# SSM layer, windowed attention with sinks and two gated feed-forward layers

A Trainium2 kernel in raw Bass, and a series of changes to it. Each change is traced through the code, then its result is given.

The kernel runs a two-layer trunk: a state-space layer computed in `BATCHES` = 8 batches of `GB` = 8 groups, a GLU projection and a feed-forward layer, then windowed attention with sinks and a second feed-forward layer. In the state-space loop Pool builds the read vectors and turn factors, DVE builds the injections and states, PE transposes and multiplies, ACT evacuates PSUM and applies the gelu, and SP places the lag blocks of `k_lag` into the Toeplitz buffer `k_toep`. The later projections split weights and activations into a high and a low part and add three products per block in PSUM. Double or triple slots such as `k_toep[:, b % 2]`, `turn[:, b % 2]` and `read[:, b % 3]` let batches overlap. Named semaphores order the engines, and the `step` helpers of Pool and DVE make an engine wait for its own earlier instructions.

## The inputs

The reference program's inputs, by name, type and shape:

~~~text
x: float32 [1, 512, 1024]
meta_tokens: float32 [16, 1024]
ln_mix: float32 [2, 1024]
ln_ffn: float32 [2, 1024]
ssm_lam_re: float32 [1, 64, 64]
ssm_lam_im: float32 [1, 64, 64]
ssm_log_dt: float32 [1, 64]
ssm_b_re: float32 [1, 64, 64, 16]
ssm_b_im: float32 [1, 64, 64, 16]
ssm_c_re: float32 [1, 64, 16, 64]
ssm_c_im: float32 [1, 64, 16, 64]
ssm_d: float32 [1, 1024]
ssm_w_glu_a: float32 [1, 1024, 1024]
ssm_w_glu_b: float32 [1, 1024, 1024]
attn_w_qkv: float32 [1, 1024, 1536]
attn_b_qkv: float32 [1, 1536]
attn_sinks: float32 [1, 16]
attn_w_o: float32 [1, 1024, 1024]
attn_b_o: float32 [1, 1024]
ffn_w_gate: float32 [2, 1024, 2816]
ffn_w_up: float32 [2, 1024, 2816]
ffn_w_down: float32 [2, 2816, 1024]
ln_f: float32 [1024]
~~~

## The kernel

This version passes the check below. Parts that the changes do not touch are left out, as marked.

~~~python
import math
from contextlib import ExitStack
import concourse.bass as bass
from concourse import mybir
F32 = mybir.dt.float32
F32R = mybir.dt.float32r
ALU = mybir.AluOpType
ACT = mybir.ActivationFunctionType
AX_X = mybir.AxisListType.X
P = 128
D = 1024
KB = D // P
SEQ, META = 512, 16
L = SEQ + META
HALF = L // 2
EPS = 1e-5
GROUPS, GROUP, STATE = 64, 16, 64
T = P // GROUP
C = L // T
CS = C - 1
PAIRS = GROUPS // 2
BATCHES = 8
TA = 8
PB = PAIRS // BATCHES
GB = 2 * PB
LOG2E = 1.0 / math.log(2.0)
ROUND = 1.5 * 2.0 ** 23
TWO_PI_HIGH = 6.28125
TWO_PI_LOW = 2 * math.pi - TWO_PI_HIGH
PI_BELOW = 3.1415925
LAM_NAMES = ("lam_bar_re", "lam_bar_im", "w_re", "w_im", "decay", "turn_re", "turn_im")
HEADS, KV_HEADS, HD = 16, 4, 64
HPK = HEADS // KV_HEADS
CHUNK = 64
QB = 2 * CHUNK
BLOCKS = SEQ // QB
BAND = 2 * CHUNK
WIN = META + BAND
WINDOWS = SEQ // CHUNK - 1
HALVES = ((0, 0), (0, 1), (1, 0), (1, 1))
STEPS = KV_HEADS * BLOCKS
WO_STEPS = (13, 15)
QUERY_STEPS = (0, 2, 4, 6, 8, 10)
SCALE = 1.0 / math.sqrt(HD)
FF = -(-8 * D // (3 * 256)) * 256
FB = FF // P
DOWN_TILES = ((0, 6), (6, 6), (12, 5), (17, 5))
QUAD_GLU, N_GLU = 0, 4
QUAD_UP = (4, 28)
N_UP = FB // 2
QUAD_DOWN = (QUAD_UP[0] + N_UP, QUAD_UP[1] + N_UP)
N_DOWN = 4
QUAD_KV = QUAD_DOWN[0] + 2 * N_DOWN
QUAD_Q = QUAD_KV + 1
QUAD_WO = QUAD_Q + 2
assert QUAD_WO + 2 == QUAD_UP[1]
LAST_BLOCK = 4 * (QUAD_DOWN[1] + 2 * N_DOWN) - 1
VEC = {"ln_ffn0": 0, "ln_mix1": 8, "ln_ffn1": 16, "ln_f": 24, "b_o": 32, "b_qkv": 40}
VECS = 52
def trunk(nc, x, meta_tokens, ln_mix, ln_ffn, lam_re, lam_im, log_dt, b_re, b_im, c_re, c_im,
# ... lines 61 to 63 left out
    with ctx:
        def sb(name, shape, dt=F32, scope=ctx):
            return scope.enter_context(nc.sbuf_tensor(name, shape, dt))
        def sem(name):
            return ctx.enter_context(nc.semaphore(name))
# ... lines 69 to 81 left out
        q_bias = sb("q_bias", [P, KB])
        sink_row = sb("sink_row", [P, HEADS])
        mean_sq = sb("mean_sq", [P, 8])
        rstd = sb("rstd", [P, 8])
        banks = ctx.enter_context(nc.psum_tensor("banks", [P, 8, 512], F32))
        y_dram = nc.dram_tensor("y_dram", (BATCHES, T, GROUP, GB, C), F32, kind="Internal").ap()
        k_dram = nc.dram_tensor("k_dram", (BATCHES, GROUP, 2, PB, 2 * T - 1, GROUP), F32, kind="Internal").ap()
        early = ExitStack()
        row = {k: sb("row_" + k, [PAIRS, P], scope=early) for k in ("lam_re", "lam_im", "decay_arg", "angle")}
        cols_in = sb("cols_in", [P, 4, PAIRS], scope=early)
        col = {k: sb("col_" + k, [P, PAIRS], scope=early) for k in (
            "turns", "abs_angle", "sin", "cos", "mag", "t0", "t1", "t2", "t3", "lr1")}
        two = sb("two", [P, PAIRS], scope=early)
# ... lines 95 to 191 left out
        res_t, res_copied, u_normed, u_tr, u_copied = sem("res_t"), sem("res_copied"), sem("u_normed"), sem("u_tr"), sem("u_copied")
        inj_ready, inj_tr, inj_copied = sem("inj_ready"), sem("inj_tr"), sem("inj_copied")
        turn_ready, read_ready, raw_c_copied = sem("turn_ready"), sem("read_ready"), sem("raw_c_copied")
        v_ready, v_taken, k_ready, k_copied, toep_cleared = sem("v_ready"), sem("v_taken"), sem("k_ready"), sem("k_copied"), sem("toep_cleared")
        k_ready_d, state_ready, y_ready, gelu_ready, y_placed, y_stored, bbar_placed = sem("k_ready_d"), sem("state_ready"), sem("y_ready"), sem("gelu_ready"), sem("y_placed"), sem("y_stored"), sem("bbar_placed")
        gt_rounded, gt_split, pairs_cleared = sem("gt_rounded"), sem("gt_split"), sem("pairs_cleared")
        fine_ready, powers_ready, k_stored, zeros_stored = sem("fine_ready"), sem("powers_ready"), sem("k_stored"), sem("zeros_stored")
        kv_scaled, kv_ready, v_meta_ready, v_tr, v_rows_ready = sem("kv_scaled"), sem("kv_ready"), sem("v_meta_ready"), sem("v_tr"), sem("v_rows_ready")
        q_scaled, q_ready, scores_ready, shifted, prob_ready = sem("q_scaled"), sem("q_ready"), sem("scores_ready"), sem("shifted"), sem("prob_ready")
        prob_scaled, prob_tr, prob_t_ready = sem("prob_scaled"), sem("prob_tr"), sem("prob_t_ready")
        o_ready, o_rounded, o_split = sem("o_ready"), sem("o_rounded"), sem("o_split")
        scaled_ready, out_tr, out_copied = sem("scaled_ready"), sem("out_tr"), sem("out_copied")
        sem_debug = sem("sem_debug")
        block = ctx.enter_context(nc.Block())
        def halves(n):
            return [(0, HALF), (HALF, HALF)] if n == L else [(META, SEQ)]
        def bank_view(first, n):
            return banks[:, first:first + 2, 0:HALF] if n == L else banks[:, first, 0:SEQ]
        def cols(ap, n):
            return ap.rearrange("p (h c) -> p h c", h=2) if n == L else ap[:, META:L]
        def norm_tiles(n):
            return (88, 6, 0) if n == L else (128, 4, META)
        def rows(ap, m, a=0, e=L):
            return ap[:, m, a:e] if isinstance(m, int) else ap[:, bass.ds(m, 1), a:e].rearrange("p o c -> p (o c)")
        def gain_of(name, m):
            return vecs[:, VEC[name] + m:VEC[name] + m + 1] if isinstance(m, int) else vecs[:, bass.ds(m + VEC[name], 1)]
        def rstd_banks(n):
            return banks[:, 6:8, 0:HALF] if n == L else banks[:, 7, :]
        def scores_of(s):
            b0 = 2 + 2 * (s % 2)
            return banks[:, b0:b0 + 2, 0:2 * WIN].rearrange("p h (c k) -> p h c k", c=2)
        def meta_of(s):
            return banks[0:4 * META, 2 + 2 * (s % 2), 2 * WIN:2 * WIN + P]
        def heads_out(o, s):
            kv, b = s // BLOCKS, s % BLOCKS
            return o[:, 2 * kv:2 * kv + 2, b * QB:(b + 1) * QB].rearrange("p j (c q) -> p c j q", c=2)
        def dump(sp):
            if debug is not None:
                sp.wait_ge(gt_split, BATCHES)
                if stop >= 1:
                    sp.wait_ge(sq_added, {1: KB, 2: 2 * KB, 3: 3 * KB}[stop])
# ... lines 233 to 236 left out
                if stop == 0:
                    sp.dma_start(debug["u"], u_state[:]).then_inc(sem_debug, 16)
                    sp.dma_start(debug["residual"], residual[:]).then_inc(sem_debug, 16)
                    sp.wait_ge(sem_debug, 48)
# ... lines 241 to 243 left out
        def _(sp):
            def load_tile(quad, tile, src, rows=KB, wait=True):
                if wait:
                    sp.wait_ge(w_split, 4 * quad + 2 * tile - 2)
                sp.dma_start(raw[:, tile, 0:rows, :], src).then_inc(raw_loaded[tile], 16)
            def by_rows(w):
                return w.rearrange("(k p) n -> p k n", p=P)
            def place_lags(b):
                sp.wait_ge(k_ready_d, b + 1)
                for j in range(2):
                    sp.dma_start(k_dram[b, :, j, :, T - 1:, :].rearrange("q r t c -> q r (t c)"),
                                 k_lag[j * GROUP:(j + 1) * GROUP].rearrange("q r t c -> q r (t c)")).then_inc(k_stored, 16)
                if b == 0:
                    sp.wait_ge(zeros_stored, 16)
                if b >= 2:
                    sp.wait_ge(y_ready, b - 1)
                sp.wait_ge(k_stored, 32 * (b + 1))
                for s in range(T):
                    sp.dma_start(
                        k_toep[(T - 1 - s) * GROUP:(T - s) * GROUP, b % 2],
                        k_dram[b, :, :, :, T - 1 - s:2 * T - 1 - s, :].rearrange("q j r t c -> q (j r) (t c)"),
                    ).then_inc(toep_placed, 16)
            sp.dma_start(row["lam_re"][:], lam_re.rearrange("o (r j) n -> (o r) (j n)", j=2)).then_inc(rows_loaded, 16)
            sp.dma_start(row["lam_im"][:], lam_im.rearrange("o (r j) n -> (o r) (j n)", j=2)).then_inc(rows_loaded, 16)
            sp.dma_start(dt_log[:], log_dt.rearrange("o (r j) -> (o r) j", j=2)).then_inc(rows_loaded, 16)
            xv = x.rearrange("o (c s) d -> (o c) s d", s=T)
            mv = meta_tokens.rearrange("(c s) d -> c s d", s=T)
            for i in range(4):
# ... lines 272 to 286 left out
            sp.dma_start(sink_row[:], sinks[0:1, :].to_broadcast([P, HEADS])).then_inc(consts_loaded, 16)
            for name, v, n in (("ln_ffn0", ln_ffn[0], KB), ("ln_mix1", ln_mix[1], KB), ("ln_ffn1", ln_ffn[1], KB),
                               ("ln_f", ln_f, KB), ("b_o", b_o[0], KB), ("b_qkv", b_qkv[0], 12)):
                sp.dma_start(vecs_row[VEC[name]:VEC[name] + n, :], v.rearrange("(k p) -> k p", p=P)).then_inc(consts_loaded, 16)
            for i in range(N_GLU):
                if i == 1:
                    sp.wait_ge(toep_cleared, 1)
                    sp.dma_start(k_dram.rearrange("b q j r t c -> (b q j r) (t c)")[:, 0:(T - 1) * GROUP].rearrange("(p m) n -> p m n", p=P),
                                 k_toep[:, 0, 0:BATCHES, 0:(T - 1) * GROUP]).then_inc(zeros_stored, 16)
                    place_lags(0)
                    for b in range(BATCHES):
                        if b + 1 < BATCHES:
                            place_lags(b + 1)
                if stop <= 0:
                    continue
                load_tile(i, 0, by_rows(w_glu_b[0])[:, :, 2 * P * i:2 * P * (i + 1)], wait=i > 0)
                load_tile(i, 1, by_rows(w_glu_a[0])[:, :, 2 * P * i:2 * P * (i + 1)], wait=i > 0)
            if stop <= 1:
                if stop == 1:
# ... lines 306 to 343 left out
        def _(pool):
            steps = [0]
            def step(ins):
                ins.then_inc(pool_step, 1)
                steps[0] += 1
                pool.wait_ge(pool_step, steps[0])
            nc.gpsimd.memset(ones[:], 1.0)
            nc.gpsimd.memset(neg_half[:], -0.5)
# ... lines 352 to 354 left out
            nc.gpsimd.affine_select(out=ident[:], in_=ident[:], compare_op=ALU.not_equal, fill=1.0, base=0,
                                    pattern=[[-1, P]], channel_multiplier=1).then_inc(consts_made, 1)
            pool.wait_ge(dt_arg, 1)
            nc.gpsimd.tensor_tensor(dt_row[:], two[0:PAIRS, 0:2], dt_log2[:], ALU.pow).then_inc(dt_ready, 1)
            pool.wait_ge(mag_arg, 1)
            nc.gpsimd.tensor_tensor(col["mag"][:], two[:], cols_in[:, 2], ALU.pow).then_inc(mag_ready, 1)
            pool.wait_ge(mean_ready0, 1)
            nc.gpsimd.tensor_tensor(rstd[0:C, 0:T], mean_sq[0:C, 0:T], neg_half[0:C, 0:T], ALU.pow).then_inc(rstd0, 1)
            def cmul(dr, di, ar, ai, br, bi, t0, t1):
                nc.gpsimd.tensor_tensor(dr, ar, br, ALU.mult)
                nc.gpsimd.tensor_tensor(t0, ai, bi, ALU.mult)
                nc.gpsimd.tensor_tensor(di, ar, bi, ALU.mult)
                step(nc.gpsimd.tensor_tensor(t1, ai, br, ALU.mult))
                nc.gpsimd.tensor_tensor(dr, dr, t0, ALU.subtract)
                step(nc.gpsimd.tensor_tensor(di, di, t1, ALU.add))
            pool.wait_ge(fine_ready, 1)
            for tab, first in ((coarse, fine[:, :, :, TA]),):
                nc.gpsimd.memset(tab[:, 0, :, 0:1], 1.0)
# ... lines 373 to 379 left out
                         table_t[:, 0, :, 0:k], table_t[:, 1, :, 0:k])
                    k *= 2
            def turns(b):
                pr = slice(b * PB, (b + 1) * PB)
                if b >= 2:
                    pool.wait_ge(state_ready, b - 1)
                if b >= 1:
                    pool.wait_ge(turn_ready, b)
                shape = [P, PB, TA, TA]
                fr, fi = (fine[:, i, pr, 0:TA].unsqueeze(2).to_broadcast(shape) for i in range(2))
                gr, gi = (coarse[:, i, pr, 0:TA].unsqueeze(3).to_broadcast(shape) for i in range(2))
                tr, ti = (turn[:, b % 2, i, :, 0:TA * TA].rearrange("p r (a f) -> p r a f", f=TA) for i in range(2))
                nc.gpsimd.tensor_tensor(tr, gr, fr, ALU.mult)
                nc.gpsimd.tensor_tensor(turn_t[:, 0], gi, fi, ALU.mult)
                nc.gpsimd.tensor_tensor(ti, gr, fi, ALU.mult)
                step(nc.gpsimd.tensor_tensor(turn_t[:, 1], gi, fr, ALU.mult))
                nc.gpsimd.tensor_copy(turn[:, b % 2, 0, :, TA * TA], coarse[:, 0, pr, TA])
                nc.gpsimd.tensor_copy(turn[:, b % 2, 1, :, TA * TA], coarse[:, 1, pr, TA])
                nc.gpsimd.tensor_tensor(tr, tr, turn_t[:, 0], ALU.subtract)
                nc.gpsimd.tensor_tensor(ti, ti, turn_t[:, 1], ALU.add).then_inc(turn_ready, 1)
            def reads(b):
                pr = slice(b * PB, (b + 1) * PB)
                if b >= 3:
                    pool.wait_ge(y_ready, b - 2)
                rr, ri = read[:, b % 3, 0], read[:, b % 3, 1]
                cr = nat["c_re"][:, pr, :].unsqueeze(2)
                ci = nat["neg_c_im"][:, pr, :].unsqueeze(2)
                shape = [P, PB, T, GROUP]
                lr = powr[:, 0, 1:T + 1, pr].rearrange("p t r -> p r t").unsqueeze(3).to_broadcast(shape)
                li = powr[:, 1, 1:T + 1, pr].rearrange("p t r -> p r t").unsqueeze(3).to_broadcast(shape)
                crb, cib = cr.to_broadcast(shape), ci.to_broadcast(shape)
                nc.gpsimd.tensor_copy(rr[:, :, 0, :], nat["c_re"][:, pr, :])
                nc.gpsimd.tensor_copy(ri[:, :, 0, :], nat["neg_c_im"][:, pr, :])
                nc.gpsimd.tensor_tensor(rr[:, :, 1:, :], crb, lr, ALU.mult)
                step(nc.gpsimd.tensor_tensor(read_t[:], cib, li, ALU.mult))
                nc.gpsimd.tensor_tensor(rr[:, :, 1:, :], rr[:, :, 1:, :], read_t[:], ALU.add)
                step(nc.gpsimd.tensor_tensor(ri[:, :, 1:, :], cib, lr, ALU.mult))
                step(nc.gpsimd.tensor_tensor(read_t[:], crb, li, ALU.mult))
                nc.gpsimd.tensor_tensor(ri[:, :, 1:, :], ri[:, :, 1:, :], read_t[:], ALU.subtract).then_inc(read_ready, 1)
            pool.wait_ge(nat_copied, 4)
            nc.gpsimd.memset(k_toep[:, 0], 0.0).then_inc(toep_cleared, 1)
            pool.wait_ge(powers_ready, 1)
            reads(0)
            pool.wait_ge(nat_ready, 1)
            turns(0)
            for b in range(1, BATCHES):
                turns(b)
                reads(b)
            if stop <= 1:
                return
            def norm(index, n):
                tt, nt, _ = norm_tiles(n)
                pool.wait_ge(mean_taken, index + 1)
                nc.gpsimd.tensor_tensor(rstd[0:tt, 0:nt], mean_sq[0:tt, 0:nt], neg_half[0:tt, 0:nt],
                                        ALU.pow).then_inc(rstd_ready, 1)
            def feed_forward(layer, n, it0):
                a, e = (0, L) if n == L else (META, L)
                with pool.Fori(0, N_UP, 1) as i:
                    for j in range(2):
                        pool.wait_ge(gate_ready, 2 * i + (2 * it0 + j + 1))
                        nc.gpsimd.tensor_tensor(gate[:, j, a:e], gate[:, j, a:e], rstd_row[:, a:e], ALU.mult).then_inc(gate_scaled, 1)
            norm(0, L)
# ... lines 442 to 444 left out
            norm(1, L)
            pool.wait_ge(w_used, 4 * QUAD_KV)
            step(nc.gpsimd.memset(v_meta_t[:], 0.0))
            pool.wait_ge(kv_ready, 4)
            for i in range(4):
                ins = nc.gpsimd.tensor_copy(v_meta_t[:, :, i, i * META:(i + 1) * META], v_t[:, :, 0:META])
# ... lines 451 to 457 left out
        def _(act):
            def round_weights(quad, off, wait=True):
                quad, off = quad + off // 4, off % 4
                slot, j = off // 2, off % 2
                act.wait_ge(raw_loaded[slot], 16 * (quad + 1))
                if wait:
                    act.wait_ge(w_used, 4 * quad + off - 1)
                nc.scalar.copy(w_high[:, j], raw[:, slot, :, j * P:(j + 1) * P]).then_inc(w_rounded, 1)
# ... lines 466 to 475 left out
            for i in range(5):
# ... lines 477 to 483 left out
                for h in range(2 * i - 2, 2 * i):
                    if i >= 1:
                        act.wait_ge(u_tr, h + 1)
                        b0 = 2 * (h % 2)
                        nc.scalar.copy(u_state[:, 8 * h:8 * h + 8, :].rearrange("p (h g) c -> p h (g c)", h=2),
                                       banks[:, b0:b0 + 2, 0:4 * C]).then_inc(u_copied, 1)
            act.wait_ge(vecs_t, 1)
# ... lines 491 to 493 left out
            def front(b):
                act.wait_ge(inj_tr, b + 1)
                if b >= 1:
                    act.wait_ge(v_ready, b)
                nc.scalar.copy(inj_T[:].rearrange("p r i n -> p (r i n)").rearrange("p (h n) -> p h n", h=2),
                               banks[:, 0:2, :]).then_inc(inj_copied, 1)
            def lags(b):
                act.wait_ge(k_ready, b + 1)
                if b >= 1:
                    act.wait_ge(k_stored, 32 * b)
                nc.scalar.copy(k_lag[:].rearrange("q r t c -> q (r t c)"), banks[0:2 * GROUP, 4 + b % 2, :]).then_inc(k_copied, 1)
            def gelu(b):
                act.wait_ge(y_ready, b + 1)
                if b >= 2:
                    act.wait_ge(y_stored, 16 * (b - 1))
                nc.scalar.activation(y_act[:, b % 2].rearrange("p (r j) c -> p j r c", j=2),
                                     banks[:, 6:8, 0:4 * C].rearrange("p j (r c) -> p j r c", r=PB),
                                     ACT.Gelu_apprx_tanh).then_inc(gelu_ready, 1)
            def store_outputs(b):
                act.wait_ge(gelu_ready, b + 1)
                nc.scalar.dma_start(y_dram[b].rearrange("s q g c -> (s q) (g c)"),
                                    y_act[:, b % 2].rearrange("p g c -> p (g c)")).then_inc(y_stored, 16)
            def load_outputs(b):
                act.wait_ge(y_stored, 16 * (b + 1))
                if b >= 2:
                    act.wait_ge(gt_split, b - 1)
                for g in range(GB):
                    nc.scalar.dma_start(y_feat[g * GROUP:(g + 1) * GROUP, b % 2],
                                        y_dram[b, :, :, g, :].rearrange("s q c -> q s c")).then_inc(y_placed, 16)
            def round_input(b):
                act.wait_ge(y_placed, 16 * GB * (b + 1))
                nc.scalar.copy(glu_high[:, b], y_feat[:, b % 2].rearrange("p s c -> p (s c)")).then_inc(gt_rounded, 1)
            front(0)
            lags(0)
            for b in range(BATCHES):
                if b + 1 < BATCHES:
                    front(b + 1)
                    if b >= 1:
                        load_outputs(b - 1)
                    lags(b + 1)
                else:
                    load_outputs(b - 1)
                if b >= 1:
                    round_input(b - 1)
                gelu(b)
                store_outputs(b)
            load_outputs(BATCHES - 1)
            round_input(BATCHES - 1)
            if stop <= 0:
                return
            round_weights(0, 0, wait=False)
            round_weights(0, 1, wait=False)
            def updated(k, m, n, gain):
                act.wait_ge(added, k + 1)
                act.wait_ge(sq_added, k)
                a, e = (0, L) if n == L else (META, L)
                if gain != "ln_f":
                    nc.scalar.mul(rows(x_high, m, a, e), rows(residual, m, a, e), gain_of(gain, m)).then_inc(x_rounded, 1)
                nc.scalar.activation(square[:, a:e], rows(residual, m, a, e), ACT.Square).then_inc(squared, 1)
            def gated(quad, it, func, n):
                for j in range(2):
                    act.wait_ge(w_used, 4 * quad + j + 1)
                    if it > 0:
                        act.wait_ge(up_taken, 2 * it - 1 + j)
                    nc.scalar.activation(cols(gate[:, j], n), bank_view(2 * j, n), func).then_inc(gate_ready, 1)
                    round_weights(quad, 2 + j)
                for j in range(2):
                    round_weights(quad, 4 + j)
            for i in range(N_GLU):
                gated(QUAD_GLU + i, i, ACT.Sigmoid, L)
                for j in range(2):
                    updated(2 * i + j, 2 * i + j, L, "ln_ffn0")
            if stop <= 1:
                return
            def spread_norm(index, n):
                act.wait_ge(rstd_spread, index + 1)
                nc.scalar.copy(cols(rstd_row[:], n), rstd_banks(n)).then_inc(rstd_copied, 1)
            def feed_forward(layer, n, it0, adds0, index, gain):
                a, e = (0, L) if n == L else (META, L)
                def up(i, first=False):
                    quad = QUAD_UP[layer] + i
                    for j in range(2):
                        round_weights(quad, 2 + j)
                        if first and j == 0:
                            spread_norm(index, n)
                        act.wait_ge(pre_ready, 2 * i + (2 * N_UP * layer + j + 1))
                        nc.scalar.activation(gate[:, j, a:e], gate[:, j, a:e], ACT.Silu).then_inc(gate_ready, 1)
                    for j in range(2):
                        round_weights(quad, 4 + j)
                        act.wait_ge(up_taken, 2 * i + (2 * it0 + j + 1))
                        nc.scalar.copy(rows(a_high, 2 * i + j, a, e), prod[:, j, a:e]).then_inc(a_rounded, 1)
# ... lines 585 to 614 left out
            def query_block(i):
                kv, j = i // 2, i % 2
                act.wait_ge(q_scaled, i + 1)
                if kv >= 2:
                    act.wait_ge(scores_ready, (kv - 1) * BLOCKS)
                nc.scalar.activation(q_t[:, kv % 2, j, :], gate[:, j, 0:SEQ], ACT.Identity, scale=SCALE,
                                     bias=q_bias[:, i:i + 1]).then_inc(q_ready, 1)
            def exponentials(s):
                b = s % BLOCKS
                act.wait_ge(shifted, s + 1)
                for h, c in HALVES:
                    w = META + CHUNK if b == 0 and c == 0 else WIN
                    nc.scalar.activation(prob_e[:, h, c, 0:w], scores_of(s)[:, h, c, 0:w], ACT.Exp,
                                         bias=neg_max[:, s % 2, h, c:c + 1], accum_out=denom[:, s % 2, h, c:c + 1])
                nc.scalar.activation(sink_exp[:, s % 2], sink_exp[:, s % 2], ACT.Exp).then_inc(prob_ready, 1)
            def prob_transposed(s):
                act.wait_ge(prob_tr, s + 1)
                if s >= 2:
                    act.wait_ge(o_ready, s - 1)
                nc.scalar.copy(prob_tb[:, s % 2].rearrange("p i q -> p (i q)"), banks[:, 6, :])
                nc.scalar.copy(prob_tm[:, s % 2], meta_of(s)).then_inc(prob_t_ready, 1)
            def out_high(s):
                act.wait_ge(o_ready, s + 1)
                nc.scalar.copy(heads_out(o_high, s), banks[:, 7, 0:2 * P].rearrange("p (c j q) -> p c j q", c=2, j=2)).then_inc(o_rounded, 1)
# ... lines 639 to 670 left out
        def _(dve):
            steps = [0]
            def mark(ins):
                ins.then_inc(dve_step, 1)
                steps[0] += 1
            def step(ins):
                mark(ins)
                dve.wait_ge(dve_step, steps[0])
            def split_weights(quad, off):
                quad, off = quad + off // 4, off % 4
                slot, j = off // 2, off % 2
                dve.wait_ge(w_rounded, 4 * quad + (off + 1))
                nc.vector.tensor_tensor(w_low[:, j], raw[:, slot, :, j * P:(j + 1) * P], w_high[:, j],
                                        ALU.subtract).then_inc(w_split, 1)
            TT, TS, STT = nc.vector.tensor_tensor, nc.vector.tensor_scalar, nc.vector.scalar_tensor_tensor
# ... lines 686 to 723 left out
            def natural(i, k, sign):
                dve.wait_ge(nat_tr, i + 1)
                TS(nat[k][:].rearrange("p r q -> p q r"),
                   banks[:, 4 + i % 2, 0:GROUP * PAIRS].rearrange("p (q r) -> p q r", q=GROUP), sign, None, ALU.mult).then_inc(nat_copied, 1)
# ... lines 728 to 760 left out
            def cmul(dr, di, ar, ai, br, bi, t0, t1):
                TT(dr, ar, br, ALU.mult)
                TT(t0, ai, bi, ALU.mult)
                TT(di, ar, bi, ALU.mult)
                step(TT(t1, ai, br, ALU.mult))
                TT(dr, dr, t0, ALU.subtract)
                step(TT(di, di, t1, ALU.add))
# ... lines 768 to 779 left out
            natural(3, "neg_c_im", -1.0)
            nc.vector.memset(pow_t[:, 0, 0, 0:1], 0.0).then_inc(fine_ready, 1)
            nc.vector.memset(powr[:, 0, 0], 1.0)
            nc.vector.memset(powr[:, 1, 0], 0.0)
            step(nc.vector.tensor_copy(powr[:, :, 1], lam_t[:, 0:2]))
            k = 1
            while k < T:
# ... lines 787 to 789 left out
                k *= 2
            nc.vector.memset(pow_t[:, 0, 0, 0:1], 0.0).then_inc(powers_ready, 1)
            dve.wait_ge(nat_copied, 4)
            dve.wait_ge(gain_loaded, 32)
            TT(nat["b_re"][:], nat["b_re"][:], gain_nat[:], ALU.mult)
            step(TT(nat["b_im"][:], nat["b_im"][:], gain_nat[:], ALU.mult))
            wr = lam_t[:, 2].unsqueeze(2).to_broadcast([P, PAIRS, GROUP])
            wi = lam_t[:, 3].unsqueeze(2).to_broadcast([P, PAIRS, GROUP])
            nat_t = turn_t[:].rearrange("p i r a f -> p (i r a f)").rearrange("p (r q) -> p r q", q=GROUP)
            step(TT(nat_t, nat["b_re"][:], wi, ALU.mult))
            TT(nat["b_re"][:], nat["b_re"][:], wr, ALU.mult)
            sc = inj_t[:].rearrange("p r s q -> p (r s q)").rearrange("p (r q) -> p r q", q=GROUP)
            step(TT(sc, nat["b_im"][:], wi, ALU.mult))
            step(TT(nat["b_re"][:], nat["b_re"][:], sc, ALU.subtract))
            step(TT(nat["b_im"][:], nat["b_im"][:], wr, ALU.mult))
            TT(nat["b_im"][:], nat["b_im"][:], nat_t, ALU.add).then_inc(nat_ready, 1)
            dve.wait_ge(nat_ready, 1)
            dve.wait_ge(pairs_cleared, 1)
# ... lines 808 to 812 left out
            def make_injection(b):
                pr = slice(b * PB, (b + 1) * PB)
                shape = [P, PB, T, GROUP]
                lr = powr[:, 0, 0:T, pr].rearrange("p t r -> p r t").unsqueeze(3).to_broadcast(shape)
                li = powr[:, 1, 0:T, pr].rearrange("p t r -> p r t").unsqueeze(3).to_broadcast(shape)
                br = nat["b_re"][:, pr, :].unsqueeze(2).to_broadcast(shape)
                bi = nat["b_im"][:, pr, :].unsqueeze(2).to_broadcast(shape)
                if b >= 1:
                    dve.wait_ge(inj_tr, b)
                TT(inj[:, 0], br, lr, ALU.mult)
                step(TT(inj_t[:], bi, li, ALU.mult))
                TT(inj[:, 0], inj[:, 0], inj_t[:], ALU.subtract)
                step(TT(inj[:, 1], bi, lr, ALU.mult))
                step(TT(inj_t[:], br, li, ALU.mult))
                TT(inj[:, 1], inj[:, 1], inj_t[:], ALU.add).then_inc(inj_ready, 1)
# ... lines 828 to 835 left out
            def skip_joins(b):
                dve.wait_ge(k_copied, b + 1)
                TT(k_lag[:, :, 0, :], k_lag[:, :, 0, :], d_diag[:, b * PB:(b + 1) * PB, :], ALU.add).then_inc(k_ready_d, 1)
            def split_input(b):
                dve.wait_ge(gt_rounded, b + 1)
                TT(glu_low[:, b], y_feat[:, b % 2].rearrange("p s c -> p (s c)"), glu_high[:, b], ALU.subtract).then_inc(gt_split, 1)
            skip_joins(0)
            make_injection(1)
            for b in range(BATCHES):
# ... lines 845 to 848 left out
                vi = banks[:, 3, 0:PB * CS].rearrange("p (r c) -> p r c", r=PB)
                dve.wait_ge(turn_ready, b + 1)
                dve.wait_ge(v_ready, b + 1)
                TT(z[:, 0], vr, tr, ALU.mult)
                TT(zt[:, 0], vi, ti, ALU.mult)
                TT(z[:, 1], vi, tr, ALU.mult)
                TT(zt[:, 1], vr, ti, ALU.mult).then_inc(v_taken, 1)
                dve.wait_ge(v_taken, b + 1)
                TT(z[:, 0], z[:, 0], zt[:, 0], ALU.add)
                step(TT(z[:, 1], z[:, 1], zt[:, 1], ALU.subtract))
# ... lines 859 to 867 left out
                TT(state[:, 0], zt[:, 0], zt[:, 1], ALU.subtract)
                TT(state[:, 1], z[:, 0], z[:, 1], ALU.add).then_inc(state_ready, 1)
                if b + 2 < BATCHES:
                    make_injection(b + 2)
                if b + 1 < BATCHES:
                    skip_joins(b + 1)
                if b >= 2:
                    split_input(b - 2)
            split_input(BATCHES - 2)
            split_input(BATCHES - 1)
            if stop <= 0:
                return
            step(nc.vector.memset(sq_sum[:], 0.0))
            split_weights(0, 0)
            split_weights(0, 1)
            def updated(k, m, n, gain):
                a, e = (0, L) if n == L else (META, L)
                if gain != "ln_f":
                    dve.wait_ge(x_rounded, k + 1)
                    STT(rows(x_low, m, a, e), rows(residual, m, a, e), gain_of(gain, m), rows(x_high, m, a, e),
                        ALU.mult, ALU.subtract).then_inc(x_split, 1)
                dve.wait_ge(squared, k + 1)
                TT(sq_sum[:, a:e], sq_sum[:, a:e], square[:, a:e], ALU.add).then_inc(sq_added, 1)
            for i in range(N_GLU):
                quad = QUAD_GLU + i
                for j in range(2):
                    split_weights(quad, 2 + j)
                for j in range(2):
                    dve.wait_ge(w_used, 4 * quad + 2 + j + 1)
# ... lines 897 to 917 left out
            def feed_forward(layer, n, it0, adds0, index, gain):
                a, e = (0, L) if n == L else (META, L)
                def up(i, first=False):
                    quad = QUAD_UP[layer] + i
                    for j in range(2):
# ... lines 923 to 972 left out
            def query_block(i):
                dve.wait_ge(w_used, 4 * QUAD_Q + i + 1)
                if i < 2:
                    dve.wait_ge(kv_ready, 2)
                else:
                    dve.wait_ge(q_ready, i - 1)
                TT(gate[:, i % 2, 0:SEQ], banks[:, i % 2, :], rstd_row[:, META:], ALU.mult).then_inc(q_scaled, 1)
# ... lines 980 to 1006 left out
            def out_low(s):
                dve.wait_ge(o_rounded, s + 1)
                TT(heads_out(o_low, s), banks[:, 7, 0:2 * P].rearrange("p (c j q) -> p c j q", c=2, j=2),
                   heads_out(o_high, s), ALU.subtract).then_inc(o_split, 1)
# ... lines 1011 to 1037 left out
        def _(pe):
            def product(quad, off, first_k, nk, xh, xl, bank, n, start=True, stop=True, each=None, w_k=0, used=True):
                quad, off = quad + off // 4, off % 4
                j = off % 2
                pe.wait_ge(w_split, 4 * quad + (off + 1))
                parts = halves(n)
                for k in range(w_k, w_k + nk):
                    if each:
                        each(k)
                    for w, xx in ((w_high, xh), (w_high, xl), (w_low, xh)):
                        for h, (c0, cn) in enumerate(parts):
                            last_one = k == w_k + nk - 1 and w is w_low
                            base = 0 if xx is not o_high and xx is not o_low else -META
                            ins = nc.tensor.matmul(banks[:, bank + h, 0:cn], w[:, j, k, :],
                                                   xx[:, first_k + k, c0 + base:c0 + base + cn],
                                                   start=start and k == 0 and w is w_high and xx is xh,
                                                   stop=stop and last_one)
                if used:
                    ins.then_inc(w_used, 1)
# ... lines 1057 to 1081 left out
            pe.wait_ge(consts_loaded, 11 * 16)
            nc.tensor.transpose(banks[:, 4, 0:VECS], vecs_row[:], ident[0:VECS, 0:VECS]).then_inc(vecs_t, 1)
            for i in range(8):
                pe.wait_ge(u_normed, i // 2 + 1)
# ... lines 1086 to 1094 left out
            def front(b):
                pe.wait_ge(inj_ready, b + 1)
                if b == 0:
                    pe.wait_ge(u_copied, 8)
                if b >= 1:
                    pe.wait_ge(inj_copied, b)
                for r_ in range(PB):
                    for i in range(2):
                        n = 2 * r_ + i
                        ins = nc.tensor.transpose(banks[:, n // 4, (n % 4) * P:(n % 4 + 1) * P],
                                                  inj[:, i, r_].rearrange("p s q -> p (s q)"), ident[:])
                ins.then_inc(inj_tr, 1)
                pe.wait_ge(inj_copied, b + 1)
                if b >= 1:
                    pe.wait_ge(v_taken, b)
                for r_ in range(PB):
                    for j in range(2):
                        for i in range(2):
                            ins = nc.tensor.matmul(banks[j * STATE:(j + 1) * STATE, 2 + i, r_ * CS:(r_ + 1) * CS],
                                                   inj_T[:, r_, i, j * STATE:(j + 1) * STATE],
                                                   u_state[:, b * GB + 2 * r_ + j, 0:CS], start=True, stop=True)
                ins.then_inc(v_ready, 1)
            def lags(b):
                pe.wait_ge(read_ready, b + 1)
                if b == 0:
                    pe.wait_ge(bbar_placed, 1)
                    pe.wait_ge(vecs_ready, 1)
                if b >= 2:
                    pe.wait_ge(k_copied, b - 1)
                for r_ in range(PB):
                    for i in range(2):
                        ins = nc.tensor.matmul(banks[0:2 * GROUP, 4 + b % 2, r_ * P:(r_ + 1) * P], bbar_pair[:, i, b * PB + r_, :],
                                               read[:, b % 3, i, r_, 0:T].rearrange("p t q -> p (t q)"),
                                               start=i == 0, stop=i == 1)
                ins.then_inc(k_ready, 1)
            def outputs(b):
                pe.wait_ge(toep_placed, 16 * T * (b + 1))
                pe.wait_ge(state_ready, b + 1)
                if b >= 1:
                    pe.wait_ge(gelu_ready, b)
                for g in range(GB):
                    r_, j = g // 2, g % 2
                    bank, c0 = 6 + j, r_ * C
                    nc.tensor.matmul(banks[:, bank, c0:c0 + C], k_toep[:, b % 2, j * PB + r_, :], u_state[:, b * GB + g, :],
                                     start=True, stop=False)
                    for i in range(2):
                        hs = slice(j * STATE, (j + 1) * STATE)
                        ins = nc.tensor.matmul(banks[:, bank, c0 + 1:c0 + C],
                                               read[hs, b % 3, i, r_, 1:T + 1].rearrange("p t q -> p (t q)"),
                                               state[hs, i, r_, :], start=False, stop=i == 1)
                ins.then_inc(y_ready, 1)
            front(0)
            lags(0)
            for b in range(BATCHES):
                if b + 1 < BATCHES:
                    front(b + 1)
                    lags(b + 1)
                outputs(b)
            if stop <= 0:
                return
            pe.wait_ge(gt_split, BATCHES)
            for i in range(N_GLU):
                for off in range(4):
                    if i > 0:
                        pe.wait_ge(gate_ready if off < 2 else up_taken, 2 * i + (off % 2 - 1))
                    product(QUAD_GLU + i, off, 0, KB, glu_high, glu_low, 2 * off, L)
            if stop <= 1:
                return
            def mean(index, n):
                tt, nt, c0 = norm_tiles(n)
                pe.wait_ge(sq_added, KB * (index + 1))
                for t in range(nt):
                    ins = nc.tensor.matmul(banks[0:tt, 7, t:t + 1], sq_sum[:, c0 + t * tt:c0 + (t + 1) * tt], ones[:, 0:1],
                                           start=True, stop=True)
                ins.then_inc(mean_summed, 1)
            def spread(index, n):
                tt, nt, _ = norm_tiles(n)
                pe.wait_ge(diag_ready, index + 1)
                for t in range(nt):
                    o = rstd_banks(n)[:, t // 3, (t % 3) * tt:(t % 3 + 1) * tt] if n == L else rstd_banks(n)[:, t * tt:(t + 1) * tt]
                    ins = nc.tensor.matmul(o, ones[0:tt, :], diag[0:tt, t * tt:(t + 1) * tt], start=True, stop=True)
                ins.then_inc(rstd_spread, 1)
            def first_quad(quad, index, n, bank_free, up_free):
                for off in range(4):
# ... lines 1179 to 1184 left out
                    product(quad, off, 0, KB, x_high, x_low, 2 * off, n,
                            each=(lambda k: pe.wait_ge(x_split, KB * index + k + 1)) if off == 0 else None)
                    if off == 0:
                        mean(index, n)
# ... lines 1189 to 1199 left out
                def down(i):
                    q = QUAD_DOWN[layer] + 2 * i
                    for off in range(8):
                        k0, nk = DOWN_TILES[off // 2]
                        if off < 2:
                            pe.wait_ge(added, 2 * i + (adds0 - 1 + off))
                        product(q, off, k0, nk, a_high, a_low, 2 * (off % 2), n, start=off < 2, stop=off >= 6)
# ... lines 1207 to 1214 left out
            def query_block(i):
                if i < 2:
                    pe.wait_ge(kv_scaled, 1)
                else:
                    pe.wait_ge(q_scaled, i - 1)
                product(QUAD_Q, i, 0, KB, x_high, x_low, i % 2, SEQ)
# ... lines 1221 to 1277 left out
            for s in range(STEPS + 2):
# ... lines 1279 to 1286 left out
                if s in WO_STEPS:
                    m = WO_STEPS.index(s)
                    pe.wait_ge(q_scaled, KB)
                    product(QUAD_WO, m, 0, KB - 2, o_high, o_low, m, SEQ, stop=False, used=False,
                            each=lambda k: pe.wait_ge(o_split, (k // 2 + 1) * BLOCKS))
            pe.wait_ge(o_split, STEPS)
            for m in range(KB):
# ... lines 1294 to 1312 left out
_INS = ["x", "meta_tokens", "ln_mix", "ln_ffn", "ssm_lam_re", "ssm_lam_im", "ssm_log_dt", "ssm_b_re", "ssm_b_im",
        "ssm_c_re", "ssm_c_im", "ssm_d", "ssm_w_glu_a", "ssm_w_glu_b", "attn_w_qkv", "attn_b_qkv", "attn_sinks",
        "attn_w_o", "attn_b_o", "ffn_w_gate", "ffn_w_up", "ffn_w_down", "ln_f"]
def kernel(**inputs):
# ... lines 1317 to 1322 left out
    for name in _INS:
        a = _np.ascontiguousarray(inputs[name])
        arrays[f"in_{name}"] = a
        args.append(nc.dram_tensor(f"in_{name}", a.shape, _mybir.dt.from_np(a.dtype), kind="ExternalInput").ap())
    args.append(nc.dram_tensor("out", (1, SEQ, D), F32, kind="ExternalOutput").ap())
# ... lines 1328 to 1331 left out
~~~

## The check

Each version is built for the chip and then run in the instruction-level simulator with its race detector on. The run must end, and the outputs must be finite and agree with the reference within bounds. A version can fail by a data race (a PSUM bank conflict among them), a semaphore race, a deadlock, NaN or inf, wrong values, a read of memory that it has not written, or a refusal by the build. The simulator fills memory that was never written with NaN and refuses most reads of bytes that still belong to an earlier tile.

## Change 1, to the kernel above

~~~diff
--- before.py
+++ after.py
@@ -85,7 +85,6 @@
         rstd = sb("rstd", [P, 8])
         banks = ctx.enter_context(nc.psum_tensor("banks", [P, 8, 512], F32))
         y_dram = nc.dram_tensor("y_dram", (BATCHES, T, GROUP, GB, C), F32, kind="Internal").ap()
-        k_dram = nc.dram_tensor("k_dram", (BATCHES, GROUP, 2, PB, 2 * T - 1, GROUP), F32, kind="Internal").ap()
         early = ExitStack()
         row = {k: sb("row_" + k, [PAIRS, P], scope=early) for k in ("lam_re", "lam_im", "decay_arg", "angle")}
         cols_in = sb("cols_in", [P, 4, PAIRS], scope=early)
@@ -195,7 +194,7 @@
         v_ready, v_taken, k_ready, k_copied, toep_cleared = sem("v_ready"), sem("v_taken"), sem("k_ready"), sem("k_copied"), sem("toep_cleared")
         k_ready_d, state_ready, y_ready, gelu_ready, y_placed, y_stored, bbar_placed = sem("k_ready_d"), sem("state_ready"), sem("y_ready"), sem("gelu_ready"), sem("y_placed"), sem("y_stored"), sem("bbar_placed")
         gt_rounded, gt_split, pairs_cleared = sem("gt_rounded"), sem("gt_split"), sem("pairs_cleared")
-        fine_ready, powers_ready, k_stored, zeros_stored = sem("fine_ready"), sem("powers_ready"), sem("k_stored"), sem("zeros_stored")
+        fine_ready, powers_ready = sem("fine_ready"), sem("powers_ready")
         kv_scaled, kv_ready, v_meta_ready, v_tr, v_rows_ready = sem("kv_scaled"), sem("kv_ready"), sem("v_meta_ready"), sem("v_tr"), sem("v_rows_ready")
         q_scaled, q_ready, scores_ready, shifted, prob_ready = sem("q_scaled"), sem("q_ready"), sem("scores_ready"), sem("shifted"), sem("prob_ready")
         prob_scaled, prob_tr, prob_t_ready = sem("prob_scaled"), sem("prob_tr"), sem("prob_t_ready")
@@ -250,19 +249,16 @@
                 return w.rearrange("(k p) n -> p k n", p=P)
             def place_lags(b):
                 sp.wait_ge(k_ready_d, b + 1)
-                for j in range(2):
-                    sp.dma_start(k_dram[b, :, j, :, T - 1:, :].rearrange("q r t c -> q r (t c)"),
-                                 k_lag[j * GROUP:(j + 1) * GROUP].rearrange("q r t c -> q r (t c)")).then_inc(k_stored, 16)
                 if b == 0:
-                    sp.wait_ge(zeros_stored, 16)
+                    sp.wait_ge(toep_cleared, 1)
                 if b >= 2:
                     sp.wait_ge(y_ready, b - 1)
-                sp.wait_ge(k_stored, 32 * (b + 1))
                 for s in range(T):
-                    sp.dma_start(
-                        k_toep[(T - 1 - s) * GROUP:(T - s) * GROUP, b % 2],
-                        k_dram[b, :, :, :, T - 1 - s:2 * T - 1 - s, :].rearrange("q j r t c -> q (j r) (t c)"),
-                    ).then_inc(toep_placed, 16)
+                    for j in range(2):
+                        sp.dma_start(
+                            k_toep[(T - 1 - s) * GROUP:(T - s) * GROUP, b % 2, j::2, s * GROUP:],
+                            k_lag[j * GROUP:(j + 1) * GROUP, :, 0:T - s, :].rearrange("q r t c -> q r (t c)"),
+                        ).then_inc(toep_placed, 16)
             sp.dma_start(row["lam_re"][:], lam_re.rearrange("o (r j) n -> (o r) (j n)", j=2)).then_inc(rows_loaded, 16)
             sp.dma_start(row["lam_im"][:], lam_im.rearrange("o (r j) n -> (o r) (j n)", j=2)).then_inc(rows_loaded, 16)
             sp.dma_start(dt_log[:], log_dt.rearrange("o (r j) -> (o r) j", j=2)).then_inc(rows_loaded, 16)
@@ -290,9 +286,6 @@
                 sp.dma_start(vecs_row[VEC[name]:VEC[name] + n, :], v.rearrange("(k p) -> k p", p=P)).then_inc(consts_loaded, 16)
             for i in range(N_GLU):
                 if i == 1:
-                    sp.wait_ge(toep_cleared, 1)
-                    sp.dma_start(k_dram.rearrange("b q j r t c -> (b q j r) (t c)")[:, 0:(T - 1) * GROUP].rearrange("(p m) n -> p m n", p=P),
-                                 k_toep[:, 0, 0:BATCHES, 0:(T - 1) * GROUP]).then_inc(zeros_stored, 16)
                     place_lags(0)
                     for b in range(BATCHES):
                         if b + 1 < BATCHES:
@@ -383,8 +376,6 @@
                 pr = slice(b * PB, (b + 1) * PB)
                 if b >= 2:
                     pool.wait_ge(state_ready, b - 1)
-                if b >= 1:
-                    pool.wait_ge(turn_ready, b)
                 shape = [P, PB, TA, TA]
                 fr, fi = (fine[:, i, pr, 0:TA].unsqueeze(2).to_broadcast(shape) for i in range(2))
                 gr, gi = (coarse[:, i, pr, 0:TA].unsqueeze(3).to_broadcast(shape) for i in range(2))
@@ -417,9 +408,9 @@
                 step(nc.gpsimd.tensor_tensor(read_t[:], crb, li, ALU.mult))
                 nc.gpsimd.tensor_tensor(ri[:, :, 1:, :], ri[:, :, 1:, :], read_t[:], ALU.subtract).then_inc(read_ready, 1)
             pool.wait_ge(nat_copied, 4)
-            nc.gpsimd.memset(k_toep[:, 0], 0.0).then_inc(toep_cleared, 1)
             pool.wait_ge(powers_ready, 1)
             reads(0)
+            nc.gpsimd.memset(k_toep[:], 0.0).then_inc(toep_cleared, 1)
             pool.wait_ge(nat_ready, 1)
             turns(0)
             for b in range(1, BATCHES):
@@ -500,7 +491,7 @@
             def lags(b):
                 act.wait_ge(k_ready, b + 1)
                 if b >= 1:
-                    act.wait_ge(k_stored, 32 * b)
+                    act.wait_ge(toep_placed, 16 * 2 * T * b)
                 nc.scalar.copy(k_lag[:].rearrange("q r t c -> q (r t c)"), banks[0:2 * GROUP, 4 + b % 2, :]).then_inc(k_copied, 1)
             def gelu(b):
                 act.wait_ge(y_ready, b + 1)
@@ -1128,14 +1119,14 @@
                                                start=i == 0, stop=i == 1)
                 ins.then_inc(k_ready, 1)
             def outputs(b):
-                pe.wait_ge(toep_placed, 16 * T * (b + 1))
+                pe.wait_ge(toep_placed, 16 * 2 * T * (b + 1))
                 pe.wait_ge(state_ready, b + 1)
                 if b >= 1:
                     pe.wait_ge(gelu_ready, b)
                 for g in range(GB):
                     r_, j = g // 2, g % 2
                     bank, c0 = 6 + j, r_ * C
-                    nc.tensor.matmul(banks[:, bank, c0:c0 + C], k_toep[:, b % 2, j * PB + r_, :], u_state[:, b * GB + g, :],
+                    nc.tensor.matmul(banks[:, bank, c0:c0 + C], k_toep[:, b % 2, g, :], u_state[:, b * GB + g, :],
                                      start=True, stop=False)
                     for i in range(2):
                         hs = slice(j * STATE, (j + 1) * STATE)
~~~

This change places lags from `k_lag` straight into a fully cleared `k_toep`, without `k_dram`, and drops the `turn_ready` wait in `turns`. Two things are to be checked: whether each `turns` call writes `turn_t` only after the previous call's last reads of it have completed, and whether the `toep_placed` counts cover every DMA before `lags` rewrites `k_lag` and `outputs` reads `k_toep`.

`turns(0)` on Pool writes both halves of `turn_t` and waits through `step` for the second product. It then issues two copies, the subtract that reads `turn_t[:, 0]` and the add that reads `turn_t[:, 1]`; the add raises `turn_ready` to 1. `turns(1)` follows directly: `if b >= 2` skips its wait, and no Pool wait stands between that `step` and its first two products. Its second instruction, `nc.gpsimd.tensor_tensor(turn_t[:, 0], gi, fi, ALU.mult)`, overwrites the operand of a subtract whose completion nothing has confirmed.

The Trainium skill (GPSIMD Engine Reference) lets a Q7 core start an instruction once its share of the previous one is finished, and each core keeps its own 16 partitions, so by that page each core finishes its share of the subtract before it overwrites the operand. The race detector asks for a wait.

`place_lags` issues 8 × 2 = 16 DMAs of 16 increments, 256 per batch. `lags(b)` waits for 256·b and `outputs(b)` for 256·(b + 1). The DMAs of batch b + 1 need `skip_joins(b + 1)`, which follows the copy in `lags(b + 1)`, so they cannot fill an earlier count. The counts hold; the `turn_t` write is a data race.

Verdict: it fails with a data race.

Result: the version failed with a data race.

~~~text
RaceCondition: Single-core race (core 0)
WRITE(turn_t) without proper synchronization with prior op READ(turn_t) which is Pool instruction #51, but this WRITE is only synchronized with Pool instructions through #48.
Prior Instruction I-475 :  PL TensorTensor out=[dt.float32@turn_set:[[1040, 128], [65, 4], [1, 64]]] in=[dt.float32@turn_set:[[1040, 128], [65, 4], [1, 64]], dt.float32@turn_t_set:[[512, 128], [1, 256]]] op=AluOpType.subtract 
Current Instruction I-478 :  PL TensorTensor out=[dt.float32@turn_t_set:[[512, 128], [1, 256]]] in=[dt.float32@coarse_set+324:[[576, 128], [9, 4], [1, 8], [0, 8]], dt.float32@fine_set+324:[[576, 128], [9, 4], [0, 8], [1, 8]]] op=AluOpType.mult 
~~~

## Change 2, to the kernel above

~~~diff
--- before.py
+++ after.py
@@ -85,7 +85,6 @@
         rstd = sb("rstd", [P, 8])
         banks = ctx.enter_context(nc.psum_tensor("banks", [P, 8, 512], F32))
         y_dram = nc.dram_tensor("y_dram", (BATCHES, T, GROUP, GB, C), F32, kind="Internal").ap()
-        k_dram = nc.dram_tensor("k_dram", (BATCHES, GROUP, 2, PB, 2 * T - 1, GROUP), F32, kind="Internal").ap()
         early = ExitStack()
         row = {k: sb("row_" + k, [PAIRS, P], scope=early) for k in ("lam_re", "lam_im", "decay_arg", "angle")}
         cols_in = sb("cols_in", [P, 4, PAIRS], scope=early)
@@ -195,7 +194,7 @@
         v_ready, v_taken, k_ready, k_copied, toep_cleared = sem("v_ready"), sem("v_taken"), sem("k_ready"), sem("k_copied"), sem("toep_cleared")
         k_ready_d, state_ready, y_ready, gelu_ready, y_placed, y_stored, bbar_placed = sem("k_ready_d"), sem("state_ready"), sem("y_ready"), sem("gelu_ready"), sem("y_placed"), sem("y_stored"), sem("bbar_placed")
         gt_rounded, gt_split, pairs_cleared = sem("gt_rounded"), sem("gt_split"), sem("pairs_cleared")
-        fine_ready, powers_ready, k_stored, zeros_stored = sem("fine_ready"), sem("powers_ready"), sem("k_stored"), sem("zeros_stored")
+        fine_ready, powers_ready = sem("fine_ready"), sem("powers_ready")
         kv_scaled, kv_ready, v_meta_ready, v_tr, v_rows_ready = sem("kv_scaled"), sem("kv_ready"), sem("v_meta_ready"), sem("v_tr"), sem("v_rows_ready")
         q_scaled, q_ready, scores_ready, shifted, prob_ready = sem("q_scaled"), sem("q_ready"), sem("scores_ready"), sem("shifted"), sem("prob_ready")
         prob_scaled, prob_tr, prob_t_ready = sem("prob_scaled"), sem("prob_tr"), sem("prob_t_ready")
@@ -250,19 +249,16 @@
                 return w.rearrange("(k p) n -> p k n", p=P)
             def place_lags(b):
                 sp.wait_ge(k_ready_d, b + 1)
-                for j in range(2):
-                    sp.dma_start(k_dram[b, :, j, :, T - 1:, :].rearrange("q r t c -> q r (t c)"),
-                                 k_lag[j * GROUP:(j + 1) * GROUP].rearrange("q r t c -> q r (t c)")).then_inc(k_stored, 16)
                 if b == 0:
-                    sp.wait_ge(zeros_stored, 16)
+                    sp.wait_ge(toep_cleared, 1)
                 if b >= 2:
                     sp.wait_ge(y_ready, b - 1)
-                sp.wait_ge(k_stored, 32 * (b + 1))
                 for s in range(T):
-                    sp.dma_start(
-                        k_toep[(T - 1 - s) * GROUP:(T - s) * GROUP, b % 2],
-                        k_dram[b, :, :, :, T - 1 - s:2 * T - 1 - s, :].rearrange("q j r t c -> q (j r) (t c)"),
-                    ).then_inc(toep_placed, 16)
+                    for j in range(2):
+                        sp.dma_start(
+                            k_toep[(T - 1 - s) * GROUP:(T - s) * GROUP, b % 2, j::2, s * GROUP:],
+                            k_lag[j * GROUP:(j + 1) * GROUP, :, 0:T - s, :].rearrange("q r t c -> q r (t c)"),
+                        ).then_inc(toep_placed, 16)
             sp.dma_start(row["lam_re"][:], lam_re.rearrange("o (r j) n -> (o r) (j n)", j=2)).then_inc(rows_loaded, 16)
             sp.dma_start(row["lam_im"][:], lam_im.rearrange("o (r j) n -> (o r) (j n)", j=2)).then_inc(rows_loaded, 16)
             sp.dma_start(dt_log[:], log_dt.rearrange("o (r j) -> (o r) j", j=2)).then_inc(rows_loaded, 16)
@@ -290,9 +286,6 @@
                 sp.dma_start(vecs_row[VEC[name]:VEC[name] + n, :], v.rearrange("(k p) -> k p", p=P)).then_inc(consts_loaded, 16)
             for i in range(N_GLU):
                 if i == 1:
-                    sp.wait_ge(toep_cleared, 1)
-                    sp.dma_start(k_dram.rearrange("b q j r t c -> (b q j r) (t c)")[:, 0:(T - 1) * GROUP].rearrange("(p m) n -> p m n", p=P),
-                                 k_toep[:, 0, 0:BATCHES, 0:(T - 1) * GROUP]).then_inc(zeros_stored, 16)
                     place_lags(0)
                     for b in range(BATCHES):
                         if b + 1 < BATCHES:
@@ -417,9 +410,9 @@
                 step(nc.gpsimd.tensor_tensor(read_t[:], crb, li, ALU.mult))
                 nc.gpsimd.tensor_tensor(ri[:, :, 1:, :], ri[:, :, 1:, :], read_t[:], ALU.subtract).then_inc(read_ready, 1)
             pool.wait_ge(nat_copied, 4)
-            nc.gpsimd.memset(k_toep[:, 0], 0.0).then_inc(toep_cleared, 1)
             pool.wait_ge(powers_ready, 1)
             reads(0)
+            nc.gpsimd.memset(k_toep[:], 0.0).then_inc(toep_cleared, 1)
             pool.wait_ge(nat_ready, 1)
             turns(0)
             for b in range(1, BATCHES):
@@ -500,7 +493,7 @@
             def lags(b):
                 act.wait_ge(k_ready, b + 1)
                 if b >= 1:
-                    act.wait_ge(k_stored, 32 * b)
+                    act.wait_ge(toep_placed, 16 * 2 * T * b)
                 nc.scalar.copy(k_lag[:].rearrange("q r t c -> q (r t c)"), banks[0:2 * GROUP, 4 + b % 2, :]).then_inc(k_copied, 1)
             def gelu(b):
                 act.wait_ge(y_ready, b + 1)
@@ -1128,14 +1121,14 @@
                                                start=i == 0, stop=i == 1)
                 ins.then_inc(k_ready, 1)
             def outputs(b):
-                pe.wait_ge(toep_placed, 16 * T * (b + 1))
+                pe.wait_ge(toep_placed, 16 * 2 * T * (b + 1))
                 pe.wait_ge(state_ready, b + 1)
                 if b >= 1:
                     pe.wait_ge(gelu_ready, b)
                 for g in range(GB):
                     r_, j = g // 2, g % 2
                     bank, c0 = 6 + j, r_ * C
-                    nc.tensor.matmul(banks[:, bank, c0:c0 + C], k_toep[:, b % 2, j * PB + r_, :], u_state[:, b * GB + g, :],
+                    nc.tensor.matmul(banks[:, bank, c0:c0 + C], k_toep[:, b % 2, g, :], u_state[:, b * GB + g, :],
                                      start=True, stop=False)
                     for i in range(2):
                         hs = slice(j * STATE, (j + 1) * STATE)
~~~

This change copies lags from `k_lag` directly into `k_toep`, removing `k_dram`, and clears both halves of `k_toep` once, after `reads(0)`. Two things are to be checked: whether the `toep_placed` waits in `lags` and `outputs` cover all DMAs of their batch, and whether the cleared columns plus the shifted, interleaved writes give the matrix that `outputs` reads at index `g`.

`place_lags(b)` issues `T` × 2 = 16 DMAs, each adding 16, so a batch adds 256 = `16 * 2 * T`. ACT waits for 256·b before `lags(b)` rewrites `k_lag`, and PE waits for 256·(b + 1) before `outputs(b)` reads `k_toep`. SP starts batch b + 1 only after `k_ready_d` reaches b + 2, which needs the copy in `lags(b + 1)` and so all of batch b. No later DMA can fill an earlier count, and both waits cover their DMAs.

The memset of `k_toep[:]` zeroes both slots, and SP waits for `toep_cleared` in `place_lags(0)`, ahead of every placing DMA. For row block `T - 1 - s`, lags 0 to 7 - s go to columns from 16·s on, so column block u holds lag u - s for u >= s. No DMA writes blocks u < s, so they stay zero in every batch.

`j::2` puts pair r of half j at index 2·r + j, and `r_, j = g // 2, g % 2` makes that index `g`. From b = 2 a slot is rewritten only after `y_ready` reaches b - 1, when `outputs(b - 2)` has read it.

Verdict: it passes the check.

Result: the version passed the check.

## Change 3, on top of change 2

~~~diff
--- before.py
+++ after.py
@@ -376,8 +376,6 @@
                 pr = slice(b * PB, (b + 1) * PB)
                 if b >= 2:
                     pool.wait_ge(state_ready, b - 1)
-                if b >= 1:
-                    pool.wait_ge(turn_ready, b)
                 shape = [P, PB, TA, TA]
                 fr, fi = (fine[:, i, pr, 0:TA].unsqueeze(2).to_broadcast(shape) for i in range(2))
                 gr, gi = (coarse[:, i, pr, 0:TA].unsqueeze(3).to_broadcast(shape) for i in range(2))
@@ -788,7 +786,7 @@
             step(TT(nat["b_im"][:], nat["b_im"][:], gain_nat[:], ALU.mult))
             wr = lam_t[:, 2].unsqueeze(2).to_broadcast([P, PAIRS, GROUP])
             wi = lam_t[:, 3].unsqueeze(2).to_broadcast([P, PAIRS, GROUP])
-            nat_t = turn_t[:].rearrange("p i r a f -> p (i r a f)").rearrange("p (r q) -> p r q", q=GROUP)
+            nat_t = read_t[:].rearrange("p r s q -> p (r s q)").rearrange("p (r q) -> p r q", q=GROUP)
             step(TT(nat_t, nat["b_re"][:], wi, ALU.mult))
             TT(nat["b_re"][:], nat["b_re"][:], wr, ALU.mult)
             sc = inj_t[:].rearrange("p r s q -> p (r s q)").rearrange("p (r q) -> p r q", q=GROUP)
~~~

This change drops the `turn_ready` wait from `turns` and moves the DVE scratch view `nat_t` from `turn_t` to `read_t`. Two things are to be checked: whether `turns(1)` overwrites `turn_t` only after the last reads of it in `turns(0)` have completed, and whether DVE's use of `nat_t` is ordered against the use of `read_t` in `reads(0)`.

In `turns(0)` Pool's last wait is the `step` on the product into `turn_t[:, 1]`; the subtract and add that read `turn_t` come after it. `turns(1)` is next, its `if b >= 2` wait does not apply, and its second instruction writes `turn_t[:, 0]`. With the `turn_ready` wait gone nothing confirms those reads, so this is one unordered overwrite.

DVE increments `powers_ready`, later writes `nat_t`, now the bytes of `read_t`, and reads it last in the add that raises `nat_ready`. Pool runs `reads(0)` on `powers_ready` at 1 alone, after `nat_copied`, and writes `read_t` there twice. It waits for `nat_ready` only after `reads(0)`. Neither engine waits for the other's use of these bytes, so Pool can overwrite the product DVE still adds into `nat["b_im"]`, and DVE can overwrite a product Pool still needs.

The `read_t` conflict is met first: Pool issues `reads(0)` ahead of `turns(0)`, and `turns(0)` stands behind `pool.wait_ge(nat_ready, 1)`, which DVE satisfies only with its last read of `nat_t`. The writes of `read_t` by DVE and Pool are a data race.

Verdict: it fails with a data race.

Result: the version failed with a data race.

~~~text
RaceCondition: Single-core race (core 0)
WRITE(read_t) without proper synchronization with prior op WRITE(read_t) which is DVE instruction #108, but this WRITE is only synchronized with DVE instructions through #105.
Prior Instruction I-1958 : DVE TensorTensor wait:S[dve_step]>=40 out=[dt.float32@read_t_set:[[512, 128], [1, 512]]] in=[dt.float32@nat_b_re_set:[[512, 128], [1, 512]], dt.float32@lam_t_set+96:[[224, 128], [1, 32], [0, 16]]] op=AluOpType.mult  update:S[dve_step]++1
Current Instruction I-458 :  PL TensorTensor out=[dt.float32@read_t_set:[[512, 128], [1, 512]]] in=[dt.float32@nat_neg_c_im_set:[[512, 128], [16, 4], [0, 8], [1, 16]], dt.float32@powr_set+320:[[576, 128], [1, 4], [32, 8], [0, 16]]] op=AluOpType.mult  update:S[pool_step]++1
~~~
